# A change to a kernel

A Trainium2 kernel in Tile for eight cores. Each change is traced through the code before it is run; then its result is given, and at the end why.

## The inputs

From the reference program:

~~~python
D_MODEL = 1024
BATCH = 1
SEQ = 1024
DEPTH = 2
HEAD_DIM = 64
EPS = 1e-6
NEG_INF = -1e30
A_HEADS = 8
A_BRANCHES = ((128, 1), (512, 4), (2048, 16))
T5_BUCKETS = 32
T5_MAX_DIST = 1024
B_HEADS = 8
B_Q_RANK = 768
B_KV_RANK = 256
B_NOPE = 64
B_ROPE = 32
B_V = 64
ROPE_BASE = 10000.0
ATTN_BLOCK = 128
C_GROUPS = 8
C_GROUP_W = 64
C_CHUNK = 128
C_WIDTH = C_GROUPS * C_GROUP_W
D_HEADS = 8
GRID_W = 64
NA_ROWS = 8
NA_COLS = 16
FFN_HIDDEN = -(-8 * D_MODEL // (3 * 256)) * 256
A_WIDTH = A_HEADS * HEAD_DIM
D_WIDTH = D_HEADS * HEAD_DIM
EVEN_IN = 3 * A_WIDTH + B_Q_RANK + B_KV_RANK + B_ROPE
EVEN_MIX = A_WIDTH + B_HEADS * B_V
ODD_IN = 2 * C_WIDTH + 3 * D_WIDTH
ODD_MIX = C_WIDTH + D_WIDTH
N_EVEN = (DEPTH + 1) // 2
N_ODD = DEPTH // 2
kernel_name = 'hybrid_dilated_mla_gmlp_natten_encoder'
_drawn_inputs = setup_float32
def setup_float32(seed: int = 0) -> dict:
    key = jax.random.key(0)
    ks = jax.random.split(key, 20)
    def nrm(k, shape, scale):
        return jax.random.normal(k, shape, jnp.float32) * scale
    def gain(k, shape):
        return 1.0 + 0.05 * jax.random.normal(k, shape, jnp.float32)
    return {
        'x': nrm(ks[0], (BATCH, SEQ, D_MODEL), 1.0),
        't5_bias': nrm(ks[1], (T5_BUCKETS, A_HEADS), 0.2),
        'norm_mix': gain(ks[2], (DEPTH, D_MODEL)),
        'norm_ffn': gain(ks[3], (DEPTH, D_MODEL)),
        'ev_w_in': nrm(ks[4], (N_EVEN, D_MODEL, EVEN_IN), D_MODEL ** -0.5),
        'ev_q_gain': gain(ks[5], (N_EVEN, B_Q_RANK)),
        'ev_kv_gain': gain(ks[6], (N_EVEN, B_KV_RANK)),
        'ev_w_uq': nrm(ks[7], (N_EVEN, B_Q_RANK, B_HEADS * (B_NOPE + B_ROPE)), B_Q_RANK ** -0.5),
        'ev_w_ukv': nrm(ks[8], (N_EVEN, B_KV_RANK, B_HEADS * (B_NOPE + B_V)), B_KV_RANK ** -0.5),
        'ev_w_out': nrm(ks[9], (N_EVEN, EVEN_MIX, D_MODEL), EVEN_MIX ** -0.5),
        'od_w_in': nrm(ks[10], (N_ODD, D_MODEL, ODD_IN), D_MODEL ** -0.5),
        'od_v_gain': gain(ks[11], (N_ODD, C_WIDTH)),
        'od_w_s': nrm(ks[12], (N_ODD, C_GROUPS, C_CHUNK, C_CHUNK), C_CHUNK ** -0.5),
        'od_b_s': nrm(ks[13], (N_ODD, C_GROUPS, C_CHUNK), 0.1),
        'od_rpb': nrm(ks[14], (N_ODD, D_HEADS, 2 * NA_ROWS - 1, 2 * NA_COLS - 1), 0.2),
        'od_w_out': nrm(ks[15], (N_ODD, ODD_MIX, D_MODEL), ODD_MIX ** -0.5),
        'ffn_w_gu': nrm(ks[16], (DEPTH, D_MODEL, 2 * FFN_HIDDEN), D_MODEL ** -0.5),
        'ffn_w_down': nrm(ks[17], (DEPTH, FFN_HIDDEN, D_MODEL), FFN_HIDDEN ** -0.5),
        'final_gain': gain(ks[18], (D_MODEL,)),
    }
def setup_float32(seed=0):
    import zlib
    import numpy as np
    out = dict(_drawn_inputs(seed))
    spreads = {}
    factors = {'ev_q_gain': 8.0,
     'ev_kv_gain': 8.0,
     'od_v_gain': 42.95,
     'od_rpb': 46.394,
     't5_bias': 8.0,
     'norm_ffn': 5.379,
     'od_b_s': 21.325}
    for name, (base, spread) in spreads.items():
        noise = np.random.default_rng([zlib.crc32(name.encode()), seed]).standard_normal(out[name].shape)
        drawn = base * np.exp(spread * noise) if base else spread * noise
        out[name] = __import__('jax').numpy.asarray(drawn.astype(out[name].dtype))
    for name, factor in factors.items():
        out[name] = (out[name] * factor).astype(out[name].dtype)
    return out
def setup_inputs():
    return {k: jnp.asarray(v).astype(jnp.bfloat16) for k, v in setup_float32(0).items()}
~~~

## The kernel

This version passes the check below. Parts that the changes do not touch are left out, as marked.

~~~python
import math
import numpy as np
import ml_dtypes
import concourse.bass as bass
from concourse import mybir
BF = mybir.dt.bfloat16
F32 = mybir.dt.float32
HF = mybir.dt.float16
ACT = mybir.ActivationFunctionType
ALU = mybir.AluOpType
AX = mybir.AxisListType
ALL8 = ("core_a", "core_b", "hbm")
EPS = 1e-6
NEG = -1e30
G8 = [list(range(8))]
LNEXP = "natural_log_exp_and_others"
GELU = "gelu_apprx_tanh_and_others"
SILU = "silu_and_others"
def input_shard_spec():
    return {
        "x": (None, ALL8, None),
        "t5_bias": (None, ALL8),
        "od_rpb": (None, ALL8, None, None),
        "ffn_w_down": (None, ALL8, None),
    }
def _t5_bucket(rel):
    nb, max_exact = 16, 8
    n = np.abs(rel)
    large = max_exact + (np.log(np.maximum(n, 1) / max_exact) / math.log(1024 / max_exact) * (nb - max_exact)).astype(np.int64)
    large = np.minimum(large, nb - 1)
    return (rel > 0) * nb + np.where(n < max_exact, n, large)
# ... lines 32 to 41 left out
        hi = lg.astype(ml_dtypes.bfloat16).astype(np.float32)
# ... lines 43 to 45 left out
def _na_masks():
# ... lines 47 to 49 left out
    for rh in range(2):
        for c in range(3):
            for p in range(128):
# ... lines 53 to 55 left out
                for kr in range(12):
                    row = kr + 4 * rh
                    for kc in range(32):
                        col = kbs[c] + kc
                        ok = r0 <= row < r0 + 8 and c0 <= col < c0 + 16
                        m[p, rh * 3 + c, kr * 32 + kc] = 0.0 if ok else NEG
    return m[::-1].copy().astype(ml_dtypes.bfloat16)
def _rope():
    pos = np.arange(1024, dtype=np.float32)
    inv = (1.0 / (np.float32(10000.0) ** (np.arange(0, 32, 2, dtype=np.float32) / np.float32(32)))).astype(np.float32)
    ang = pos[:, None] * inv[None, :]
    return np.concatenate([np.cos(ang), np.sin(ang)], 1).astype(np.float32)
def _rope_t():
    t = _rope().T * np.float32(96.0 ** -0.5)
    cos, sin = t[0:16], t[16:32]
    return np.ascontiguousarray(np.concatenate([cos, cos, -sin, sin], 0)).astype(np.float32)
def kernel(tc, ins, outs):
    nc = tc.nc
    out = outs[0]
    pid = nc.sync.partition_id()
    def dconst(arr, name):
        return nc.inline_tensor(arr, name=name)
    c_id = dconst(np.eye(128, dtype=np.float32).astype(ml_dtypes.bfloat16), "c_id")
    c_flip = dconst(np.eye(128, dtype=np.float32)[::-1].copy().astype(ml_dtypes.bfloat16), "c_flip")
    c_t5 = dconst(_bias_rows(), "c_t5")
    c_na = dconst(_na_masks(), "c_na")
    c_rope = dconst(_rope(), "c_rope")
    c_ropet = dconst(_rope_t(), "c_ropet")
    e8 = np.zeros((8, 512), np.float32)
# ... lines 85 to 87 left out
    d_t5 = nc.dram_tensor("d_t5", [2, 2048], BF)
    d_rpb = nc.dram_tensor("d_rpb", [24, 64], BF)
    with tc.sbuf_pool(name="sb", bufs=1) as sb, tc.sbuf_pool(name="wk", bufs=2) as wk, \
            tc.psum_pool(name="ps", bufs=1) as ps:
        def big(nm):
            return ps.tile([128, 1024], F32, name=nm, tag="big", bufs=3)
        def sm(nm, dt=F32):
            return ps.tile([128, 512 if dt == F32 else 1024], dt, name=nm, tag="sm", bufs=2)
        chain = []
        SYNC = mybir.DependencyInfo(mybir.DependencyClass.Sync, mybir.DependencyReason.DATA)
        def bulk(out, in_, depth=3):
            d = nc.sync.dma_start(out=out, in_=in_)
            if len(chain) >= depth:
                tc.add_manual_dep(d.ins, chain[-depth].ins.name, SYNC, reason="weight stream window")
            chain.append(d)
        last_act, pend = [None], [None]
        ORDER = mybir.DependencyInfo(mybir.DependencyClass.NoSync, mybir.DependencyReason.DATA)
        def act_f(*a, **kw):
            i = nc.scalar.activation(*a, **kw)
            if pend[0] is not None:
                tc.add_manual_dep(i.ins, pend[0].ins.name, ORDER, reason="table set before use")
                pend[0] = None
            last_act[0] = i
            return i
        def set_act(name):
            i = nc.scalar.preload_act_table_set(name)
            if last_act[0] is not None:
                tc.add_manual_dep(i.ins, last_act[0].ins.name, ORDER, reason="table set after last use")
            pend[0] = i
        xs = sb.tile([128, 1024], BF, name="xs")
        nc.sync.dma_start(out=xs[:], in_=ins["x"][0])
        ident = sb.tile([128, 128], BF, name="ident")
        nc.sync.dma_start(out=ident[:], in_=c_id[:, :])
        identh = sb.tile([128, 128], HF, name="identh")
        nc.vector.tensor_copy(identh[:], ident[:])
        WIN = (0, 8, 24, 32)
        selw = sb.tile([128, 256], HF, name="selw")
        for w, ws in enumerate(WIN):
            nc.gpsimd.tensor_copy(selw[:, w * 64:(w + 1) * 64].rearrange("p (r c) -> p r c", r=2), ident[:].rearrange("p (r c) -> p r c", r=2)[:, :, ws:ws + 32])
        flip = sb.tile([128, 128], BF, name="flip")
        nc.sync.dma_start(out=flip[:], in_=c_flip[:, :])
        def bcast(ap, n, nm):
            t = sb.tile([128, n], BF, name=nm, tag="g%d" % max(n, 768), bufs=2 if n == 1024 else 1)
            nc.sync.dma_start(out=t[:], in_=ap.partition_broadcast(128))
            return t
        c5 = sb.tile([34, 4096], BF, name="c5", tag="wo")
        nc.sync.dma_start(out=c5[:], in_=c_t5[:, :])
        t5s = sb.tile([34, 1], BF, name="t5s")
        nc.vector.memset(t5s[:], 1.0)
        nc.sync.dma_start(out=t5s[0:32, :], in_=ins["t5_bias"][:, :])
        g_mix0 = bcast(ins["norm_mix"][0], 1024, "g_mix0")
        cw = sb.tile([128, 8, 1056], BF, name="cw", tag="win")
        w0 = ins["ev_w_in"][0].rearrange("(k p) n -> p k n", p=128)
        for k in range(8):
            bulk(cw[:, k, :], w0[:, k, 1536:2592])
        wA = sb.tile([128, 8, 192], BF, name="wA", tag="sA")
        for i in range(3):
            bulk(wA[:, :, i * 64:(i + 1) * 64], w0[:, :, bass.ds(pid * 64 + i * 512, 64)])
        g_q = bcast(ins["ev_q_gain"][0], 768, "g_q")
        g_kv = bcast(ins["ev_kv_gain"][0], 256, "g_kv")
        rope = sb.tile([128, 32], F32, name="rope")
        nc.sync.dma_start(out=rope[:], in_=c_rope[bass.ds(pid * 128, 128), :])
        wq = sb.tile([128, 6, 128], BF, name="wq", tag="t2c")
        bulk(wq[:, :, 0:96], ins["ev_w_uq"][0].rearrange("(k p) n -> p k n", p=128)[:, :, bass.ds(pid * 96, 96)])
        wkv = sb.tile([128, 2, 128], BF, name="wkv", tag="wkv")
        bulk(wkv[:], ins["ev_w_ukv"][0].rearrange("(k p) n -> p k n", p=128)[:, :, bass.ds(pid * 128, 128)])
        ropet = sb.tile([128, 1024], F32, name="ropet", tag="t9")
        bulk(ropet[64:128, :], c_ropet[:, :])
        eps_t = sb.tile([128, 1], F32, name="eps_t")
        nc.vector.memset(eps_t[:], EPS)
        set_act(LNEXP)
        t5v = sb.tile([1, 4096], BF, name="t5v", tag="wg")
        for hb in range(4):
            p = big("t5p")
            for q in range(2):
                nc.tensor.matmul(p[0:1, q * 512:(q + 1) * 512], t5s[:], c5[:, (hb * 2 + q) * 512:(hb * 2 + q + 1) * 512], start=True, stop=True)
            if hb % 2:
                nc.scalar.copy(t5v[:, hb * 1024:(hb + 1) * 1024], p[0:1, :])
            else:
                nc.vector.tensor_copy(t5v[:, hb * 1024:(hb + 1) * 1024], p[0:1, :])
        nc.gpsimd.dma_start(out=d_t5[:, :].rearrange("a b -> (a b)").unsqueeze(0), in_=t5v[:])
        toep = []
        for i in range(2):
            t = sb.tile([128, 1920], BF, name=f"toep{i}", tag=f"toep{i}")
            nc.gpsimd.dma_start(out=t[:], in_=bass.AP(d_t5, i * 2048, [[1, 128], [1, 1920]]))
            toep.append(t)
        toepn = sb.tile([128, 1920], BF, name="toepn", tag="act")
        def flip_toep():
            for lo, hi in ((0, 1024), (1024, 1920)):
                p = big("tfl")
                for o in range(lo, hi, 512):
                    n = min(512, hi - o)
                    nc.tensor.matmul(p[:, o - lo:o - lo + n], flip[:], toep[0][:, o:o + n], start=True, stop=True)
                if lo:
                    nc.scalar.copy(toepn[:, lo:hi], p[:, 0:hi - lo])
                else:
                    nc.vector.tensor_copy(toepn[:, lo:hi], p[:, 0:hi - lo])
        def rstd(src_parts, n, nm):
            acc = wk.tile([128, len(src_parts)], F32, name="rs_acc", tag="rs_acc", bufs=4)
            for i, s in enumerate(src_parts):
                junk = wk.tile([128, 1024], BF, name="junk", tag="junk", bufs=1)
                act_f(junk[:, 0:s.free_size()], s, ACT.Square, accum_out=acc[:, i:i + 1])
            if len(src_parts) > 1:
                nc.vector.tensor_add(acc[:, 0:1], acc[:, 0:1], acc[:, 1:2])
            r = wk.tile([128, 1], F32, name="rs_r", tag="rs_r", bufs=4)
            act_f(r[:], acc[:, 0:1], ACT.Ln, bias=eps_t[:], scale=1.0 / n)
            act_f(r[:], r[:], ACT.Exp, scale=-0.5)
            return r
        def transposes(src, nblk, dst, nm):
            p = sm("tr", src.dtype)
            idn = ident if src.dtype == BF else identh
            for k in range(nblk):
                nc.tensor.transpose(p[:, k * 128:(k + 1) * 128], src[:, k * 128:(k + 1) * 128], idn[:])
            d = dst.rearrange("p k t -> p (k t)")
            h = nblk * 64
            nc.vector.tensor_copy(d[:, 0:h], p[:, 0:h])
            nc.scalar.copy(d[:, h:2 * h], p[:, h:2 * h])
        def sq_acc(x, lo, hi, acc, i):
            junk = wk.tile([128, 1024], BF, name="junk", tag="junk", bufs=1)
            act_f(junk[:, lo:hi], x[:, lo:hi], ACT.Square, accum_out=acc[:, i:i + 1])
        def rstd_of(acc, n, parts):
            if parts > 1:
                tot = wk.tile([128, 1], F32, name="rs_t", tag="rs_t", bufs=4)
                nc.vector.tensor_reduce(tot[:], acc[:, 0:parts], axis=AX.X, op=ALU.add)
                acc = tot
            r = wk.tile([128, 1], F32, name="rs_r", tag="rs_r", bufs=4)
            act_f(r[:], acc[:, 0:1], ACT.Ln, bias=eps_t[:], scale=1.0 / n)
            act_f(r[:], r[:], ACT.Exp, scale=-0.5)
            return r
        def new_acc():
            return wk.tile([128, 4], F32, name="rs_acc4", tag="rs_acc4", bufs=2)
        def norm_T(xin, r, gain, pieces):
            h = wk.tile([128, 1024], HF, name="h", tag="h", bufs=1)
            p = sm("trn", HF)
            for q in range(2):
                s = slice(q * 512, q * 512 + 512)
                nc.vector.scalar_tensor_tensor(h[:, s], xin[:, s], r[:], gain[:, s], ALU.mult, ALU.mult)
                for k in range(q * 4, q * 4 + 4):
                    nc.tensor.transpose(p[:, k * 128:(k + 1) * 128], h[:, k * 128:(k + 1) * 128], identh[:])
                for j in (2 * q, 2 * q + 1):
                    d = pieces[j].rearrange("p k t -> p (k t)")
                    if j % 2:
                        nc.vector.tensor_copy(d, p[:, j * 256:(j + 1) * 256])
                    else:
                        nc.scalar.copy(d, p[:, j * 256:(j + 1) * 256])
        def new_hT(nm):
            return [wk.tile([128, 2, 128], HF, name=f"hT{j}", tag=f"hT{j}", bufs=1) for j in range(4)]
        def xchg(dst, src, **kw):
            with tc.collective(replica_groups=G8, shared_outs=[dst], sems=1) as cc:
                (recv,) = cc.sems
                inc = cc.remote_dma_broadcast_einops(dst, src, remote_sem=recv, **kw)
                cc.wait_inc(recv, inc, acquire=[dst])
        def a2a(dst, src):
            xchg(dst, src, rearrange="R p S f -> S p R f")
        def attn_s(at, hf):
            qT, kT, dk, bias = at["q"], at["k"], at["dk"], at["bias"]
            mx = wk.tile([128, 4], F32, name="mx", tag="mx", bufs=4)
            for ii in range(4):
                i = hf * 4 + ii
                s = big("S")
                for q in range(2):
                    c = slice(q * 512, q * 512 + 512)
                    nc.tensor.matmul(s[:, c], qT[0:dk, i * 128:(i + 1) * 128], kT[0:dk, c], start=True, stop=True)
                if bias is not None:
                    junk = wk.tile([128, 1024], HF, name="sjunk", tag="sjunk", bufs=1)
                    o = (7 - i) * 128
                    nc.vector.tensor_tensor_reduce(junk[:], s[:], bias[0][:, o:o + 1024], 1.0, -3e38, ALU.add, ALU.max, mx[:, ii:ii + 1])
                else:
                    nc.vector.tensor_reduce(mx[:, ii:ii + 1], s[:], axis=AX.X, op=ALU.max)
            return mx
        def attn_m(at, hf, mx):
            qT, dk = at["q"], at["dk"]
            negb = wk.tile([128, 4], HF, name="negb", tag="negb", bufs=4)
            nc.vector.tensor_scalar(negb[:], mx[:], -1.0, None, ALU.mult)
            p = sm("mrow")
            for i in range(4):
                nc.tensor.matmul(p[0:1, i * 128:(i + 1) * 128], negb[:, i:i + 1], ident[:], start=True, stop=True)
            nc.scalar.copy(qT[dk:dk + 1, hf * 512:(hf + 1) * 512], p[0:1, :])
        def normalize(po, o_lo, dst, src=lambda a: a):
            d_lo = 64 - o_lo
            rec = wk.tile([128, 512], F32, name="rec", tag="rec")
            act_f(rec[o_lo:o_lo + 64, :], po[d_lo:d_lo + 64, :], ACT.Ln)
            act_f(rec[o_lo:o_lo + 64, :], rec[o_lo:o_lo + 64, :], ACT.Exp, scale=-1.0)
            nc.vector.tensor_tensor(dst, src(po[o_lo:o_lo + 64, :]), src(rec[o_lo:o_lo + 64, :]), ALU.mult)
        def attn_out(at, hf, osend):
            qT, kT, dk, bias, vaug, o_lo = at["q"], at["k"], at["dk"], at["bias"], at["v"], at["o_lo"]
            po = sm("po")
            qs = slice(hf * 512, hf * 512 + 512)
            for jp in range(4):
                s = big("St")
                for jj in range(2):
                    j = jp * 2 + jj
                    c = slice(jj * 512, jj * 512 + 512)
                    nc.tensor.matmul(s[:, c], kT[0:dk + 1, j * 128:(j + 1) * 128], qT[0:dk + 1, qs], start=True, stop=bias is None)
                    if bias is not None:
                        o = (7 - j) * 128 + hf * 512
                        nc.tensor.matmul(s[:, c], flip[:], bias[1][:, o:o + 512], start=False, stop=True)
                pT = wk.tile([128, 1024], HF, name="pT", tag="pT", bufs=4)
                act_f(pT[:], s[:], ACT.Exp)
                for jj in range(2):
                    j = jp * 2 + jj
                    nc.tensor.matmul(po[:], vaug[:, j, :], pT[:, jj * 512:(jj + 1) * 512], start=j == 0, stop=j == 7)
            normalize(po, o_lo, osend[o_lo:o_lo + 64, qs])
        acc0 = new_acc()
        sq_acc(xs, 0, 1024, acc0, 0)
        hTp = new_hT("n0")
        norm_T(xs, rstd_of(acc0, 1024, 1), g_mix0, [t[:] for t in hTp])
        hal0 = [sb.tile([128, 8, 256], HF, name=f"hal0_{j}", tag=f"hall{j}") for j in range(4)]
        with tc.collective(replica_groups=G8, shared_outs=[t[:] for t in hal0], sems=4) as cc:
            incs = [cc.remote_dma_broadcast_einops(hal0[j][:], hTp[j][:].rearrange("p k t -> p (k t)"), remote_sem=cc.sems[j], repeat="R p f -> S p R f") for j in range(4)]
            for j in range(4):
                cc.wait_inc(cc.sems[j], incs[j], acquire=[hal0[j][:]])
        h0v = [t[:].rearrange("p r (k t) -> p r k t", k=2) for t in hal0]
        pb = big("pq")
        pq0, pq1, pkv = pb[:, 0:512], pb[:, 512:1024], sm("pkv")[:]
        for k in range(8):
            for p, lo, n in ((pkv, 768, 288), (pq0, 0, 384), (pq1, 384, 384)):
                nc.tensor.matmul(p[:, 0:n], hTp[k // 2][:, k % 2, :], cw[:, k, lo:lo + n], start=k == 0, stop=k == 7)
        cn = sb.tile([128, 1024], HF, name="cn", tag="cn")
        rkv = rstd([pkv[:, 0:256]], 256, "rkv")
        rq = rstd([pq0[:, 0:384], pq1[:, 0:384]], 768, "rq")
        kpe = sb.tile([128, 32], F32, name="kpe")
        nc.vector.tensor_copy(kpe[:], pkv[:, 256:288])
        nc.vector.scalar_tensor_tensor(cn[:, 768:1024], pkv[:, 0:256], rkv[:], g_kv[:], ALU.mult, ALU.mult)
        nc.vector.scalar_tensor_tensor(cn[:, 0:384], pq0[:, 0:384], rq[:], g_q[:, 0:384], ALU.mult, ALU.mult)
        nc.vector.scalar_tensor_tensor(cn[:, 384:768], pq1[:, 0:384], rq[:], g_q[:, 384:768], ALU.mult, ALU.mult)
        kr = sb.tile([128, 4, 16], F32, name="kr")
        kro = sb.tile([128, 32], HF, name="kro")
        k1, k2 = kpe[:, 0:16], kpe[:, 16:32]
        nc.vector.tensor_mul(kr[:, 0, :], k1, rope[:, 0:16])
        nc.vector.tensor_mul(kr[:, 1, :], k2, rope[:, 16:32])
        nc.vector.tensor_mul(kr[:, 2, :], k1, rope[:, 16:32])
        nc.vector.tensor_mul(kr[:, 3, :], k2, rope[:, 0:16])
        nc.vector.tensor_sub(kro[:, 0:16], kr[:, 0, :], kr[:, 1, :])
        nc.vector.tensor_add(kro[:, 16:32], kr[:, 2, :], kr[:, 3, :])
        cT = sb.tile([128, 8, 128], HF, name="cT", tag="t2d")
        transposes(cn[:], 8, cT[:], "cT")
        kpT = sb.tile([96, 128], HF, name="kpT")
        p = sm("trk", HF)
        nc.tensor.transpose(p[0:32, 0:128], kro[:], identh[:])
        nc.vector.tensor_copy(kpT[64:96, :], p[0:32, 0:128])
        qTm = sb.tile([97, 1024], HF, name="qTm", tag="t2a")
        kTm = sb.tile([97, 1024], HF, name="kTm", tag="t2b")
        cal = [sb.tile([128, 8, 256], HF, name=f"cal{j}", tag=f"part{j}") for j in range(4)]
        kpd = kTm[64:96, :].rearrange("p (r t) -> p r t", r=8)
        with tc.collective(replica_groups=G8, shared_outs=[t[:] for t in cal] + [kpd], sems=5) as cc:
            incs = [cc.remote_dma_broadcast_einops(cal[j][:], cT[:, 2 * j:2 * j + 2, :].rearrange("p k t -> p (k t)"), remote_sem=cc.sems[j], repeat="R p f -> S p R f") for j in range(4)]
            incs.append(cc.remote_dma_broadcast_einops(kpd, kpT[64:96, :], remote_sem=cc.sems[4], repeat="R p f -> S p R f"))
            for j in range(4):
                cc.wait_inc(cc.sems[j], incs[j], acquire=[cal[j][:]])
# ... lines 338 to 340 left out
        nc.vector.tensor_copy(wq[:, :, 112:128], wq[:, :, 64:80])
        osend = sb.tile([128, 1024], HF, name="osend", tag="osend")
        mixT = sb.tile([128, 8, 128], HF, name="mixT", tag="t2e")
        flip_toep()
        qTa = sb.tile([65, 1024], HF, name="qTa", tag="qT_a")
        kTa = sb.tile([65, 1024], HF, name="kTa", tag="kT_a")
        nc.vector.memset(kTa[64:65, :], 1.0)
        va = sb.tile([128, 8, 128], HF, name="va", tag="va")
        nc.vector.memset(va[:, :, 64:128], 1.0)
        pA = big("pA")
        for k in range(8):
            for hf in range(2):
                nc.tensor.matmul(pA[:, hf * 512:(hf + 1) * 512].rearrange("p (r t) -> p r t", r=4), wA[:, k, 0:128], h0v[k // 2][:, hf * 4:(hf + 1) * 4, k % 2, :], start=k == 0, stop=k == 7)
        nc.scalar.mul(qTa[0:64, :], pA[0:64, :], 0.125)
        nc.vector.tensor_copy(kTa[0:64, :], pA[64:128, :])
        atA = dict(q=qTa, k=kTa, dk=64, bias=(toepn, toep[1]), v=va, o_lo=0)
        pV = sm("pV")
        for r in range(8):
            for k in range(8):
                nc.tensor.matmul(pV[:, r * 64:(r + 1) * 64], h0v[k // 2][:, r, k % 2, :], wA[:, k, 128:192], start=k == 0, stop=k == 7)
        nc.scalar.copy(va[:, :, 0:64], pV[:].rearrange("p (r f) -> p r f", r=8))
        mA0 = attn_s(atA, 0)
        vm = sb.tile([128, 8, 128], HF, name="vm", tag="t2f")
        nc.vector.memset(vm[:, :, 0:64], 1.0)
        nc.vector.memset(kTm[96:97, :], 1.0)
        pM = big("pM")
        for k in range(6):
            for hf in range(2):
                nc.tensor.matmul(pM[:, hf * 512:(hf + 1) * 512].rearrange("p (r t) -> p r t", r=4), wq[:, k, :], cv[k // 2][:, hf * 4:(hf + 1) * 4, k % 2, :], start=k == 0, stop=k == 5)
        nc.scalar.mul(qTm[0:64, :], pM[0:64, :], 96.0 ** -0.5)
        t1 = sb.tile([96, 1024], HF, name="t1", tag="t4a")
        t2 = sb.tile([96, 1024], HF, name="t2", tag="t4b")
        nc.vector.tensor_tensor(t1[64:96, :], pM[64:96, :], ropet[64:96, :], ALU.mult)
        nc.vector.tensor_tensor(t2[64:96, :], pM[96:128, :], ropet[96:128, :], ALU.mult)
        nc.vector.tensor_tensor(qTm[64:96, :], t1[64:96, :], t2[64:96, :], ALU.add)
        mA1 = attn_s(atA, 1)
        attn_m(atA, 0, mA0)
        pK = big("pK")
        for hf in range(2):
            for k in range(2):
                nc.tensor.matmul(pK[0:64, hf * 512:(hf + 1) * 512].rearrange("p (r t) -> p r t", r=4), wkv[:, k, 0:64], cv[3][:, hf * 4:(hf + 1) * 4, k, :], start=k == 0, stop=k == 1)
        nc.scalar.copy(kTm[0:64, :], pK[0:64, :])
        pV = sm("pVm")
        for r in range(8):
            for k in range(2):
                nc.tensor.matmul(pV[:, r * 64:(r + 1) * 64], cv[3][:, r, k, :], wkv[:, k, 64:128], start=k == 0, stop=k == 1)
        nc.scalar.copy(vm[:, :, 64:128], pV[:].rearrange("p (r f) -> p r f", r=8))
        atM = dict(q=qTm, k=kTm, dk=96, bias=None, v=vm, o_lo=64)
        attn_out(atA, 0, osend)
        attn_m(atA, 1, mA1)
        mM0 = attn_s(atM, 0)
        attn_out(atA, 1, osend)
        attn_m(atM, 0, mM0)
        mM1 = attn_s(atM, 1)
        attn_out(atM, 0, osend)
        attn_m(atM, 1, mM1)
        attn_out(atM, 1, osend)
        a2a(mixT[:], osend[:].rearrange("p (s t) -> p s t", s=8))
        wo0 = sb.tile([128, 8, 1024], BF, name="wo0", tag="wo")
        wsrc = ins["ev_w_out"][0]
        for i in range(2):
            v4 = wsrc[i * 512:(i + 1) * 512, :].rearrange("(h p) d -> p h d", p=64)
            for h in range(0, 8, 4):
                bulk(wo0[i * 64:(i + 1) * 64, h:h + 4, :], v4[:, h:h + 4, :])
        def load_ffn(l):
            wg = sb.tile([128, 8, 704], BF, name=f"wg{l}", tag="wg")
            src = ins["ffn_w_gu"][l].rearrange("(k p) n -> p k n", p=128)
            for k in range(0, 8, 4):
                bulk(wg[:, k:k + 4, 0:352], src[:, k:k + 4, bass.ds(pid * 352, 352)])
                bulk(wg[:, k:k + 4, 352:704], src[:, k:k + 4, bass.ds(pid * 352 + 2816, 352)])
            wd = sb.tile([128, 3, 1024], BF, name=f"wd{l}", tag="wd")
            dsrc = ins["ffn_w_down"][l]
            for k in range(3):
                kw = 128 if k < 2 else 96
                bulk(wd[0:kw, k, :], dsrc[k * 128:k * 128 + kw, :])
            gb = bcast(ins["norm_ffn"][l], 1024, f"g_ffn{l}")
            return wg, wd, gb
        ffw0 = load_ffn(0)
        x1t = sb.tile([128, 1024], F32, name="x1t", tag="xres", bufs=2)
        acc1 = new_acc()
        for q in range(2):
            p = sm("po_")
            c = slice(q * 512, q * 512 + 512)
            for h in range(8):
                nc.tensor.matmul(p[:], mixT[:, h, :], wo0[:, h, c], start=h == 0, stop=h == 7)
            nc.vector.tensor_add(x1t[:, c], p[:], xs[:, c])
            sq_acc(x1t, q * 512, q * 512 + 512, acc1, q)
        def ffn(xin, acc, w, nm):
            wg, wd, gb = w
            hTs = new_hT(nm)
            norm_T(xin, rstd_of(acc, 1024, 2), gb, [t[:] for t in hTs])
            set_act(SILU)
            hall = [sb.tile([128, 8, 256], HF, name=f"hall{j}_" + nm, tag=f"hall{j}") for j in range(4)]
# ... lines 434 to 438 left out
            act = sb.tile([128, 3, 1024], HF, name="act_" + nm, tag="act")
            def gu_mm(p, m, half, k):
                mw = 128 if m < 2 else 96
                for o, off in ((0, 0), (512, 352)):
                    nc.tensor.matmul(p[0:mw, o:o + 512].rearrange("p (r t) -> p r t", r=4), wg[:, k, off + m * 128:off + m * 128 + mw], hv[k // 2][:, half * 4:(half + 1) * 4, k % 2, :], start=k == 0, stop=k == 7)
            def gu_act(p, m, half):
                mw = 128 if m < 2 else 96
                sg = wk.tile([128, 512], HF, name="sg", tag="pT", bufs=4)
                act_f(sg[0:mw, :], p[0:mw, 0:512], ACT.Silu)
                nc.vector.tensor_tensor(act[0:mw, m, half * 512:(half + 1) * 512], p[0:mw, 512:1024], sg[0:mw, :], ALU.mult)
# ... lines 449 to 461 left out
            part = [sb.tile([128, 8, 256], HF, name=f"part{j}_" + nm, tag=f"part{j}") for j in range(4)]
            pin = [sb.tile([128, 8, 256], HF, name=f"pin{j}_" + nm, tag=f"hall{j}") for j in range(4)]
# ... lines 464 to 480 left out
            xo = sb.tile([128, 1024], F32, name="xo_" + nm, tag="xres", bufs=2)
# ... lines 482 to 492 left out
        win1 = sb.tile([128, 8, 2592], BF, name="win1", tag="win")
        w1 = ins["od_w_in"][0].rearrange("(k p) n -> p k n", p=128)
        for lo, hi in ((1024, 2560), (0, 1024)):
# ... lines 496 to 498 left out
        wsr = sb.tile([128, 8, 128], BF, name="wsr", tag="t2c")
        nc.sync.dma_start(out=wsr[:], in_=ins["od_w_s"][0].rearrange("g i j -> i g j"))
        bs = sb.tile([8, 128], BF, name="bs")
        nc.sync.dma_start(out=bs[:], in_=ins["od_b_s"][0])
        e8t = sb.tile([8, 512], BF, name="e8t")
        nc.sync.dma_start(out=e8t[:], in_=c_e8[:, :])
        namask = sb.tile([128, 6, 384], BF, name="namask", tag="toep1")
        nc.sync.dma_start(out=namask[:], in_=c_na[:, :, :])
        rp = sb.tile([24, 64], BF, name="rp")
# ... lines 508 to 510 left out
        nat = sb.tile([128, 16, 48], BF, name="nat", tag="t3")
        for qr in range(8):
            nc.sync.dma_start(out=nat[qr * 16:(qr + 1) * 16, :, :], in_=bass.AP(d_rpb, qr * 64, [[1, 16], [64, 16], [1, 48]]))
        nbias = sb.tile([128, 6, 384], BF, name="nbias", tag="toep0")
# ... lines 515 to 520 left out
        wsT = sb.tile([128, 8, 128], BF, name="wsT", tag="t2d")
        transposes(wsr[:].rearrange("p g j -> p (g j)"), 8, wsT[:], "wsT")
        wo1c = sb.tile([128, 4, 1024], BF, name="wo1c", tag="t9")
# ... lines 524 to 526 left out
        wo1d = sb.tile([64, 8, 1024], BF, name="wo1d", tag="wo")
# ... lines 528 to 534 left out
        sD = sb.tile([128, 8, 192], HF, name="sD", tag="sA")
# ... lines 536 to 543 left out
        rD = sb.tile([128, 8, 192], HF, name="rD", tag="rA")
        a2a(rD[:], sD[:])
        u = sb.tile([128, 512], HF, name="u", tag="va")
        v = sb.tile([128, 512], F32, name="v", tag="t2e")
# ... lines 548 to 553 left out
        st = sb.tile([128, 6], F32, name="st")
        mv = sb.tile([128, 2], F32, name="mv")
        nc.vector.bn_stats(st[:], v[:])
        nc.vector.bn_aggr(mv[:], st[:])
        rv = sb.tile([128, 1], F32, name="rv")
        act_f(rv[:], mv[:, 1:2], ACT.Ln, bias=eps_t[:])
        act_f(rv[:], rv[:], ACT.Exp, scale=-0.5)
        qTd = sb.tile([65, 1024], HF, name="qTd", tag="qT_a")
        kTd = sb.tile([65, 2048], HF, name="kTd", tag="t4b")
        nc.gpsimd.memset(kTd[64:65, :], 1.0)
        vda = sb.tile([128, 16, 128], HF, name="vda", tag="t4a")
# ... lines 565 to 581 left out
        CT = (0, 1, 1, 2)
        negm = sb.tile([128, 8], F32, name="negmD")
        negb = sb.tile([128, 8], HF, name="negbD")
        dsend = sb.tile([64, 1024], HF, name="dsend", tag="t2a")
# ... lines 586 to 602 left out
        vn = sb.tile([128, 512], HF, name="vn", tag="t2f")
# ... lines 604 to 608 left out
        cmix = sb.tile([128, 512], HF, name="cmix", tag="kT_a")
        nc.vector.tensor_tensor(cmix[:], p[:], u[:], ALU.mult)
        cmT = sb.tile([128, 4, 128], HF, name="cmT")
        transposes(cmix[:], 4, cmT[:], "cmT")
        for rh in range(2):
            po = sm("poD")
            for cp in range(2):
# ... lines 616 to 624 left out
                pT = wk.tile([128, 1024], HF, name="pTD", tag="pT", bufs=4)
# ... lines 626 to 634 left out
        dT = sb.tile([64, 8, 128], HF, name="dT", tag="t2b")
        a2a(dT[:], dsend[:].rearrange("p (s t) -> p s t", s=8))
        x3 = sb.tile([128, 1024], F32, name="x3", tag="xres", bufs=2)
# ... lines 638 to 650 left out
        y = [wk.tile([128, 256], BF, name=f"y{j}", tag=f"hT{j}", bufs=1) for j in range(4)]
        yall = [sb.tile([128, 8, 256], BF, name=f"yall{j}", tag=f"part{j}") for j in range(4)]
# ... lines 653 to 663 left out
~~~

## The check

Each version is built for the chip and then run in the instruction-level simulator with its race detector on. The run must end, and the outputs must be finite and agree with the reference within bounds. A version can fail by a data race, a semaphore race, a deadlock, NaN or inf, wrong values, a read of memory that it has not written, or a refusal by the build. The simulator fills memory that was never written with NaN and refuses most reads of bytes that still belong to an earlier tile. Tile gives a tile its slot at its first write; tiles of one tag take their slots in the order in which the code first writes them, while other ready work may be reordered; a deadlock over slots is found when the kernel is built.

## Change 1, to the kernel above

~~~diff
--- before.py
+++ after.py
@@ -93,10 +93,12 @@
             return ps.tile([128, 1024], F32, name=nm, tag="big", bufs=3)
         def sm(nm, dt=F32):
             return ps.tile([128, 512 if dt == F32 else 1024], dt, name=nm, tag="sm", bufs=2)
-        chain = []
+        chain, after = [], [None]
         SYNC = mybir.DependencyInfo(mybir.DependencyClass.Sync, mybir.DependencyReason.DATA)
         def bulk(out, in_, depth=3):
             d = nc.sync.dma_start(out=out, in_=in_)
+            if after[0] is not None:
+                tc.add_manual_dep(d.ins, after[0], SYNC, reason="bulk weights behind the exchange")
             if len(chain) >= depth:
                 tc.add_manual_dep(d.ins, chain[-depth].ins.name, SYNC, reason="weight stream window")
             chain.append(d)
@@ -126,16 +128,21 @@
             nc.gpsimd.tensor_copy(selw[:, w * 64:(w + 1) * 64].rearrange("p (r c) -> p r c", r=2), ident[:].rearrange("p (r c) -> p r c", r=2)[:, :, ws:ws + 32])
         flip = sb.tile([128, 128], BF, name="flip")
         nc.sync.dma_start(out=flip[:], in_=c_flip[:, :])
-        def bcast(ap, n, nm):
-            t = sb.tile([128, n], BF, name=nm, tag="g%d" % max(n, 768), bufs=2 if n == 1024 else 1)
-            nc.sync.dma_start(out=t[:], in_=ap.partition_broadcast(128))
+        def bcast(ap, n, nm, late=True):
+            t = sb.tile([128, n], BF, name=nm, tag="g%d" % n, bufs=2 if n == 1024 else 1)
+            if late:
+                bulk(t[:], ap.partition_broadcast(128), depth=2)
+            else:
+                nc.sync.dma_start(out=t[:], in_=ap.partition_broadcast(128))
             return t
+        g_mix0 = bcast(ins["norm_mix"][0], 1024, "g_mix0", late=False)
         c5 = sb.tile([34, 4096], BF, name="c5", tag="wo")
         nc.sync.dma_start(out=c5[:], in_=c_t5[:, :])
         t5s = sb.tile([34, 1], BF, name="t5s")
         nc.vector.memset(t5s[:], 1.0)
         nc.sync.dma_start(out=t5s[0:32, :], in_=ins["t5_bias"][:, :])
-        g_mix0 = bcast(ins["norm_mix"][0], 1024, "g_mix0")
+        rope = sb.tile([128, 32], F32, name="rope")
+        nc.sync.dma_start(out=rope[:], in_=c_rope[bass.ds(pid * 128, 128), :])
         cw = sb.tile([128, 8, 1056], BF, name="cw", tag="win")
         w0 = ins["ev_w_in"][0].rearrange("(k p) n -> p k n", p=128)
         for k in range(8):
@@ -143,10 +150,8 @@
         wA = sb.tile([128, 8, 192], BF, name="wA", tag="sA")
         for i in range(3):
             bulk(wA[:, :, i * 64:(i + 1) * 64], w0[:, :, bass.ds(pid * 64 + i * 512, 64)])
+        g_kv = bcast(ins["ev_kv_gain"][0], 256, "g_kv")
         g_q = bcast(ins["ev_q_gain"][0], 768, "g_q")
-        g_kv = bcast(ins["ev_kv_gain"][0], 256, "g_kv")
-        rope = sb.tile([128, 32], F32, name="rope")
-        nc.sync.dma_start(out=rope[:], in_=c_rope[bass.ds(pid * 128, 128), :])
         wq = sb.tile([128, 6, 128], BF, name="wq", tag="t2c")
         bulk(wq[:, :, 0:96], ins["ev_w_uq"][0].rearrange("(k p) n -> p k n", p=128)[:, :, bass.ds(pid * 96, 96)])
         wkv = sb.tile([128, 2, 128], BF, name="wkv", tag="wkv")
@@ -156,32 +161,6 @@
         eps_t = sb.tile([128, 1], F32, name="eps_t")
         nc.vector.memset(eps_t[:], EPS)
         set_act(LNEXP)
-        t5v = sb.tile([1, 4096], BF, name="t5v", tag="wg")
-        for hb in range(4):
-            p = big("t5p")
-            for q in range(2):
-                nc.tensor.matmul(p[0:1, q * 512:(q + 1) * 512], t5s[:], c5[:, (hb * 2 + q) * 512:(hb * 2 + q + 1) * 512], start=True, stop=True)
-            if hb % 2:
-                nc.scalar.copy(t5v[:, hb * 1024:(hb + 1) * 1024], p[0:1, :])
-            else:
-                nc.vector.tensor_copy(t5v[:, hb * 1024:(hb + 1) * 1024], p[0:1, :])
-        nc.gpsimd.dma_start(out=d_t5[:, :].rearrange("a b -> (a b)").unsqueeze(0), in_=t5v[:])
-        toep = []
-        for i in range(2):
-            t = sb.tile([128, 1920], BF, name=f"toep{i}", tag=f"toep{i}")
-            nc.gpsimd.dma_start(out=t[:], in_=bass.AP(d_t5, i * 2048, [[1, 128], [1, 1920]]))
-            toep.append(t)
-        toepn = sb.tile([128, 1920], BF, name="toepn", tag="act")
-        def flip_toep():
-            for lo, hi in ((0, 1024), (1024, 1920)):
-                p = big("tfl")
-                for o in range(lo, hi, 512):
-                    n = min(512, hi - o)
-                    nc.tensor.matmul(p[:, o - lo:o - lo + n], flip[:], toep[0][:, o:o + n], start=True, stop=True)
-                if lo:
-                    nc.scalar.copy(toepn[:, lo:hi], p[:, 0:hi - lo])
-                else:
-                    nc.vector.tensor_copy(toepn[:, lo:hi], p[:, 0:hi - lo])
         def rstd(src_parts, n, nm):
             acc = wk.tile([128, len(src_parts)], F32, name="rs_acc", tag="rs_acc", bufs=4)
             for i, s in enumerate(src_parts):
@@ -239,23 +218,20 @@
                 cc.wait_inc(recv, inc, acquire=[dst])
         def a2a(dst, src):
             xchg(dst, src, rearrange="R p S f -> S p R f")
-        def attn_s(at, hf):
+        def s_block(at, i, mx):
             qT, kT, dk, bias = at["q"], at["k"], at["dk"], at["bias"]
-            mx = wk.tile([128, 4], F32, name="mx", tag="mx", bufs=4)
-            for ii in range(4):
-                i = hf * 4 + ii
-                s = big("S")
-                for q in range(2):
-                    c = slice(q * 512, q * 512 + 512)
-                    nc.tensor.matmul(s[:, c], qT[0:dk, i * 128:(i + 1) * 128], kT[0:dk, c], start=True, stop=True)
-                if bias is not None:
-                    junk = wk.tile([128, 1024], HF, name="sjunk", tag="sjunk", bufs=1)
-                    o = (7 - i) * 128
-                    nc.vector.tensor_tensor_reduce(junk[:], s[:], bias[0][:, o:o + 1024], 1.0, -3e38, ALU.add, ALU.max, mx[:, ii:ii + 1])
-                else:
-                    nc.vector.tensor_reduce(mx[:, ii:ii + 1], s[:], axis=AX.X, op=ALU.max)
-            return mx
-        def attn_m(at, hf, mx):
+            s = big("S")
+            for q in range(2):
+                c = slice(q * 512, q * 512 + 512)
+                nc.tensor.matmul(s[:, c], qT[0:dk, i * 128:(i + 1) * 128], kT[0:dk, c], start=True, stop=True)
+            m = mx[:, i % 4:i % 4 + 1]
+            if bias is not None:
+                junk = wk.tile([128, 1024], HF, name="sjunk", tag="sjunk", bufs=1)
+                o = (7 - i) * 128
+                nc.vector.tensor_tensor_reduce(junk[:], s[:], bias[0][:, o:o + 1024], 1.0, -3e38, ALU.add, ALU.max, m)
+            else:
+                nc.vector.tensor_reduce(m, s[:], axis=AX.X, op=ALU.max)
+        def m_row(at, hf, mx):
             qT, dk = at["q"], at["dk"]
             negb = wk.tile([128, 4], HF, name="negb", tag="negb", bufs=4)
             nc.vector.tensor_scalar(negb[:], mx[:], -1.0, None, ALU.mult)
@@ -269,25 +245,42 @@
             act_f(rec[o_lo:o_lo + 64, :], po[d_lo:d_lo + 64, :], ACT.Ln)
             act_f(rec[o_lo:o_lo + 64, :], rec[o_lo:o_lo + 64, :], ACT.Exp, scale=-1.0)
             nc.vector.tensor_tensor(dst, src(po[o_lo:o_lo + 64, :]), src(rec[o_lo:o_lo + 64, :]), ALU.mult)
-        def attn_out(at, hf, osend):
-            qT, kT, dk, bias, vaug, o_lo = at["q"], at["k"], at["dk"], at["bias"], at["v"], at["o_lo"]
-            po = sm("po")
+        def st_block(at, hf, jp):
+            qT, kT, dk, bias = at["q"], at["k"], at["dk"], at["bias"]
             qs = slice(hf * 512, hf * 512 + 512)
-            for jp in range(4):
-                s = big("St")
-                for jj in range(2):
-                    j = jp * 2 + jj
-                    c = slice(jj * 512, jj * 512 + 512)
-                    nc.tensor.matmul(s[:, c], kT[0:dk + 1, j * 128:(j + 1) * 128], qT[0:dk + 1, qs], start=True, stop=bias is None)
-                    if bias is not None:
-                        o = (7 - j) * 128 + hf * 512
-                        nc.tensor.matmul(s[:, c], flip[:], bias[1][:, o:o + 512], start=False, stop=True)
-                pT = wk.tile([128, 1024], HF, name="pT", tag="pT", bufs=4)
-                act_f(pT[:], s[:], ACT.Exp)
-                for jj in range(2):
-                    j = jp * 2 + jj
-                    nc.tensor.matmul(po[:], vaug[:, j, :], pT[:, jj * 512:(jj + 1) * 512], start=j == 0, stop=j == 7)
-            normalize(po, o_lo, osend[o_lo:o_lo + 64, qs])
+            s = big("St")
+            for jj in range(2):
+                j = jp * 2 + jj
+                c = slice(jj * 512, jj * 512 + 512)
+                nc.tensor.matmul(s[:, c], kT[0:dk + 1, j * 128:(j + 1) * 128], qT[0:dk + 1, qs], start=True, stop=bias is None)
+                if bias is not None:
+                    o = (7 - j) * 128 + hf * 512
+                    nc.tensor.matmul(s[:, c], flip[:], bias[1][:, o:o + 512], start=False, stop=True)
+            pT = wk.tile([128, 1024], HF, name="pT", tag="pT", bufs=4)
+            act_f(pT[:], s[:], ACT.Exp)
+            return pT
+        def pv_block(at, jp, po, pT):
+            for jj in range(2):
+                j = jp * 2 + jj
+                nc.tensor.matmul(po[:], at["v"][:, j, :], pT[:, jj * 512:(jj + 1) * 512], start=j == 0, stop=j == 7)
+        def phase(out_job, max_job):
+            mx = wk.tile([128, 4], F32, name="mx", tag="mx", bufs=4) if max_job else None
+            po = sm("po") if out_job else None
+            pts = []
+            for step in ("S0", "S1", "T0", "S2", "T1", "P0", "S3", "T2", "P1", "M", "T3", "P2", "P3"):
+                n = int(step[1:] or 0)
+                if step[0] == "S" and max_job:
+                    s_block(max_job[0], max_job[1] * 4 + n, mx)
+                elif step == "M" and max_job:
+                    m_row(max_job[0], max_job[1], mx)
+                elif step[0] == "T" and out_job:
+                    pts.append(st_block(out_job[0], out_job[1], n))
+                elif step[0] == "P" and out_job:
+                    pv_block(out_job[0], n, po, pts[n])
+            if out_job:
+                at, hf = out_job
+                o = at["o_lo"]
+                normalize(po, o, osend[o:o + 64, hf * 512:(hf + 1) * 512])
         acc0 = new_acc()
         sq_acc(xs, 0, 1024, acc0, 0)
         hTp = new_hT("n0")
@@ -298,6 +291,32 @@
             for j in range(4):
                 cc.wait_inc(cc.sems[j], incs[j], acquire=[hal0[j][:]])
         h0v = [t[:].rearrange("p r (k t) -> p r k t", k=2) for t in hal0]
+        t5v = sb.tile([1, 4096], BF, name="t5v", tag="wg")
+        for hb in range(4):
+            p = big("t5p")
+            for q in range(2):
+                nc.tensor.matmul(p[0:1, q * 512:(q + 1) * 512], t5s[:], c5[:, (hb * 2 + q) * 512:(hb * 2 + q + 1) * 512], start=True, stop=True)
+            if hb % 2:
+                nc.scalar.copy(t5v[:, hb * 1024:(hb + 1) * 1024], p[0:1, :])
+            else:
+                nc.vector.tensor_copy(t5v[:, hb * 1024:(hb + 1) * 1024], p[0:1, :])
+        nc.gpsimd.dma_start(out=d_t5[:, :].rearrange("a b -> (a b)").unsqueeze(0), in_=t5v[:])
+        toep = []
+        for i in range(2):
+            t = sb.tile([128, 1920], BF, name=f"toep{i}", tag=f"toep{i}")
+            nc.gpsimd.dma_start(out=t[:], in_=bass.AP(d_t5, i * 2048, [[1, 128], [1, 1920]]))
+            toep.append(t)
+        toepn = sb.tile([128, 1920], BF, name="toepn", tag="act")
+        def flip_toep():
+            for lo, hi in ((896, 1920), (0, 896)):
+                p = big("tfl")
+                for o in range(lo, hi, 512):
+                    n = min(512, hi - o)
+                    nc.tensor.matmul(p[:, o - lo:o - lo + n], flip[:], toep[0][:, o:o + n], start=True, stop=True)
+                if lo:
+                    nc.scalar.copy(toepn[:, lo:hi], p[:, 0:hi - lo])
+                else:
+                    nc.vector.tensor_copy(toepn[:, lo:hi], p[:, 0:hi - lo])
         pb = big("pq")
         pq0, pq1, pkv = pb[:, 0:512], pb[:, 512:1024], sm("pkv")[:]
         for k in range(8):
@@ -325,7 +344,7 @@
         kpT = sb.tile([96, 128], HF, name="kpT")
         p = sm("trk", HF)
         nc.tensor.transpose(p[0:32, 0:128], kro[:], identh[:])
-        nc.vector.tensor_copy(kpT[64:96, :], p[0:32, 0:128])
+        ct_done = nc.vector.tensor_copy(kpT[64:96, :], p[0:32, 0:128])
         qTm = sb.tile([97, 1024], HF, name="qTm", tag="t2a")
         kTm = sb.tile([97, 1024], HF, name="kTm", tag="t2b")
         cal = [sb.tile([128, 8, 256], HF, name=f"cal{j}", tag=f"part{j}") for j in range(4)]
@@ -341,7 +360,6 @@
         nc.vector.tensor_copy(wq[:, :, 112:128], wq[:, :, 64:80])
         osend = sb.tile([128, 1024], HF, name="osend", tag="osend")
         mixT = sb.tile([128, 8, 128], HF, name="mixT", tag="t2e")
-        flip_toep()
         qTa = sb.tile([65, 1024], HF, name="qTa", tag="qT_a")
         kTa = sb.tile([65, 1024], HF, name="kTa", tag="kT_a")
         nc.vector.memset(kTa[64:65, :], 1.0)
@@ -359,7 +377,8 @@
             for k in range(8):
                 nc.tensor.matmul(pV[:, r * 64:(r + 1) * 64], h0v[k // 2][:, r, k % 2, :], wA[:, k, 128:192], start=k == 0, stop=k == 7)
         nc.scalar.copy(va[:, :, 0:64], pV[:].rearrange("p (r f) -> p r f", r=8))
-        mA0 = attn_s(atA, 0)
+        flip_toep()
+        phase(None, (atA, 0))
         vm = sb.tile([128, 8, 128], HF, name="vm", tag="t2f")
         nc.vector.memset(vm[:, :, 0:64], 1.0)
         nc.vector.memset(kTm[96:97, :], 1.0)
@@ -373,8 +392,6 @@
         nc.vector.tensor_tensor(t1[64:96, :], pM[64:96, :], ropet[64:96, :], ALU.mult)
         nc.vector.tensor_tensor(t2[64:96, :], pM[96:128, :], ropet[96:128, :], ALU.mult)
         nc.vector.tensor_tensor(qTm[64:96, :], t1[64:96, :], t2[64:96, :], ALU.add)
-        mA1 = attn_s(atA, 1)
-        attn_m(atA, 0, mA0)
         pK = big("pK")
         for hf in range(2):
             for k in range(2):
@@ -386,22 +403,19 @@
                 nc.tensor.matmul(pV[:, r * 64:(r + 1) * 64], cv[3][:, r, k, :], wkv[:, k, 64:128], start=k == 0, stop=k == 1)
         nc.scalar.copy(vm[:, :, 64:128], pV[:].rearrange("p (r f) -> p r f", r=8))
         atM = dict(q=qTm, k=kTm, dk=96, bias=None, v=vm, o_lo=64)
-        attn_out(atA, 0, osend)
-        attn_m(atA, 1, mA1)
-        mM0 = attn_s(atM, 0)
-        attn_out(atA, 1, osend)
-        attn_m(atM, 0, mM0)
-        mM1 = attn_s(atM, 1)
-        attn_out(atM, 0, osend)
-        attn_m(atM, 1, mM1)
-        attn_out(atM, 1, osend)
+        phase((atA, 0), (atA, 1))
+        phase((atA, 1), (atM, 0))
+        phase((atM, 0), (atM, 1))
+        phase((atM, 1), None)
         a2a(mixT[:], osend[:].rearrange("p (s t) -> p s t", s=8))
         wo0 = sb.tile([128, 8, 1024], BF, name="wo0", tag="wo")
         wsrc = ins["ev_w_out"][0]
+        after[0] = ct_done.ins.name
         for i in range(2):
             v4 = wsrc[i * 512:(i + 1) * 512, :].rearrange("(h p) d -> p h d", p=64)
             for h in range(0, 8, 4):
                 bulk(wo0[i * 64:(i + 1) * 64, h:h + 4, :], v4[:, h:h + 4, :])
+        after[0] = None
         def load_ffn(l):
             wg = sb.tile([128, 8, 704], BF, name=f"wg{l}", tag="wg")
             src = ins["ffn_w_gu"][l].rearrange("(k p) n -> p k n", p=128)
~~~

### Trace

1. The diff, hunk by hunk.
   - `bulk`: gains an optional Sync dependency on `after[0]`.
   - `bcast`: tag goes from `"g%d" % max(n, 768)` to `"g%d" % n`; late loads go through `bulk(..., depth=2)`. `g_mix0` moves up.
   - `rope` moves up; `g_kv` and `g_q` swap order.
   - The t5 block (`t5v`, `toep`, `toepn`, `flip_toep`) moves behind the first exchange; flip ranges become `((896, 1920), (0, 896))`.
   - `attn_s`, `attn_m`, `attn_out` are split into `s_block`, `m_row`, `st_block`, `pv_block`, driven by `phase`. PSUM tags "big" (3) and "sm" (2), SBUF tags "pT", "mx", "negb", "sjunk".
   - `ct_done` names the `kpT` copy. `flip_toep()` moves behind the `va` copy.
   - The call sequence becomes five `phase` calls.
   - `after[0]` is set around the `wo0` loads.

2. `bulk`. `after[0]` is None until `after[0] = ct_done.ins.name`, and None again after four `wo0` loads. `ct_done` is the vector copy into `kpT[64:96, :]`, traced long before. Could the wait close a cycle? `wo0` first needs tag "wo" from `c5`, read only by the t5 matmuls; none of those depends on `wo0`. It closes forward.

3. `bcast` late loads. `bulk(t[:], ..., depth=2)` waits for `chain[-2]`, always an earlier DMA. "g1024" has 2 slots: `g_mix0`, then `g_ffn0`, then later gains as earlier ones are released. Each release hangs on a norm traced before. No cycle is visible.

4. `g_kv` and `g_q`. Before, both took "g768" with bufs=1, so `g_kv` waited for `g_q` to be released. Now "g256" and "g768" are distinct, so that wait goes and is not needed: the bytes are distinct.

5. Is there space for the new tags? The old tag rule folded every small gain into one 1536-byte slot, which looks like saving space. Bytes per partition, largest tile per tag, small tiles padded to 32:
   - xs 2048, ident 256, identh 256, selw 512, flip 256: 3328.
   - g1024 4096, g768 1536, wo 16384, t5s 32: 25376.
   - win (`win1`, 8×2592×2) 41472, sA 3072, rope 128, t2c 2048, wkv 512: 72608.
   - t9 (`wo1c`) 8192, eps_t 32, wg 11264: 92096.
   - toep0 4608, toep1 4608, act 6144: 107456.
   - wk: rs_acc 128, junk 2048, rs_r 128, rs_t 128, rs_acc4 64, h 2048, hT0-3 2048, mx 128, negb 128, sjunk 2048, rec 4096, pT 8192, together 21184: 128640.
   - hall0-3 16384, part0-3 16384: 161408.
   - cn 2048, kpe 128, kr 256, kro 64, t2d 2048, kpT 256: 166208.
   - t2a, t2b, osend, t2e, qT_a, kT_a, va, t2f, 2048 each: 182592.
   - t4a 4096, t4b 4096, wd 6144, xres 8192: 205120.
   - bs 256, e8t 1024, rp 128, t3 1536, rA 3072: 211136.
   - st, mv, rv, negmD, negbD 160, cmT 1024: 212320.

6. The limit. The Trainium skill's SBUF page gives 224 KiB active less 16 KiB of descriptor scratch, about 208 KiB usable. The kernel before the change therefore has at most about 500 bytes free on the printed tags alone, less whatever the left-out lines allocate.

7. The growth. Tag "g256" adds 512 bytes: 212832, with almost nothing left. The input `od_v_gain` has width 512 and scales `v` along the free axis in `vn = sb.tile([128, 512], ...)`, so it needs a partition broadcast. The line that loads it is left out; if it uses `bcast(..., 512, ...)`, its tag was "g768" and is now "g512", adding 1024 bytes: 213856, which is about 1,000 over. No hunk removes a tag or shrinks the largest tile of one: `c5`, `t5v`, `rope`, `pT` and `mx` keep their sizes. Even without the 512-wide gain, even a small hidden allocation would overflow. So the space is either over the limit or within a few bytes of it.

8. The moved t5 block. `t5v` still first-writes tag "wg" before `wg0`, `toepn` still precedes `act_`, and `toep0`/`toep1` precede `nbias`/`namask`. `c5` and `t5s` are loaded ahead of the matmuls. The write to `d_t5` is followed by reads of it on gpsimd, as before the move; the tracked DRAM tensor carries that dependency.

9. `flip_toep`. For (896, 1920) the pieces are 896..1408 and 1408..1920, at columns 0 and 512 of `p`, one bank each. For (0, 896): 512 and 384 columns. The copies cover 0..1920 completely. The first `s_block` reads `toepn[:, 896:1920]` at i=0, o=896, after the call.

10. `phase`. For "M", `int("" or 0)` is 0. `mx` columns 0 to 3 are written by S0..S3, all before "M". `pts[0]` is appended at T0 before P0; P3 follows T3. The "sm" order is `po` (P0), then `mrow` (M): two slots, while `pVm` is released by its copy. `mrow` is released by a scalar copy that does not wait for `po`. "big" takes S0, S1, T0, S2 in turn, each freed by its own reduce or Exp. "pT" has 4 slots for 4 tiles.

11. Maxima row. `phase(None, (atA, 0))` writes row 64 of `qTa`, half 0, before `phase((atA, 0), (atA, 1))` reads it in `st_block`. Half 1 is written at that phase's "M" and read in the next. For `atM`, half 0 is written in the third phase and half 1 in the fourth, read in the fifth. `kTm` row 96 and `vm` ones are set before. `osend` exists as a closure name before the first call. Values stay the same.

12. Weighing. The ordering and data flow of the interleaving hold; its riskiest point, `po` against `mrow` in "sm", is closed by bufs=2. What stands out is SBUF: 212320 bytes printed against about 212,800, with two previously shared gains given tags of their own. One adds 512 bytes for certain, the other probably 1024. The forecast is that the build finds no room for the pool; the uncertainty is the unseen loading of `od_v_gain` and the exact limit.

Verdict before the run: the build refuses it (chance of passing: 33 in 100).

### Result

The version was refused by the build.

~~~text
ValueError: Not enough space for pool "wk" with 20.6875 kb per partition, max_allocated=0 in MemoryType.SB. There was 19.6875 kb per partition left
Pool allocated at kernel.py:108
~~~

## Trying a fix

Step 7 found it. Pool "wk" asks for 20.6875 kb, the 21184 bytes of step 5; 19.6875 kb remained, 1024 bytes short. Tag "g256" adds 512; "g512", likely used by od_v_gain, adds 1024. Small gains must again cost no extra slots.

~~~diff
--- before.py
+++ after.py
@@ -130,5 +130,5 @@
         nc.sync.dma_start(out=flip[:], in_=c_flip[:, :])
         def bcast(ap, n, nm, late=True):
-            t = sb.tile([128, n], BF, name=nm, tag="g%d" % n, bufs=2 if n == 1024 else 1)
+            t = sb.tile([128, n], BF, name=nm, tag="t3" if n == 256 else "g%d" % max(n, 768), bufs=2 if n == 1024 else 1)
             if late:
                 bulk(t[:], ap.partition_broadcast(128), depth=2)
~~~

The gain tags return to their old total: `g_kv` borrows "t3", whose slot `nat` already sizes at 1536 bytes, and a 512-wide gain shares "g768". `g_kv` and `g_q` keep separate bytes. `nat` is written long after the last read of `g_kv`, so its wait points forward. Risks are an unseen early user of "t3" and a fault elsewhere in the reordering that the refusal hid; steps 9 to 11 make the latter unlikely. Chance of passing: 84 in 100.

The patched version passed the check.

The run confirms that the tag expression was the fault; the patched version was not run on a chip. The patch cures it for the check. It gives up the separate slot of a 512-wide gain, which likely waits for `g_q`; that load is left out. "Small gains must again cost no extra slots" is too strong: 1024 bytes freed anywhere in the SBUF pools would also make them fit, for example by giving `cn` the tag "osend", if no left-out line uses tag "cn".

## Why change 1 failed

The message gives the limit: a pool must fit in what the pools before it leave. Without `offset=`, tiles share slots only within a tag, so every new tag adds its bytes to its pool even where the tiles are small. Before the change, `max(n, 768)` put all gains narrower than 1024 into one slot of 1536 bytes. The version before the change fitted, so "g256" alone cannot make up the shortage; that "g512" is the other part is likely, since no line prints it.

On a chip. The build refuses this version, so no program exists and nothing reaches a chip.

The trace in hindsight. The forecast of a refusal was right. Steps 5 to 7 decided it: the printed tags, the limit, and the two tags added beside "g768".

Step 7 rested on the left-out load of `od_v_gain`; the result supports its guess, because 512 bytes of growth could not be 1024 short after a version that fitted. Its overshoot counts the printed tags and the guessed "g512" only.

The lines that steps 2 and 8 to 11 follow, and the "g1024" loads of step 3, also stand in the patched version, which passed.

To carry over. When a change rewrites the expression that forms a pool tag, list which tiles shared a slot under the old tag, and add each new tag's bytes to the total wherever SBUF is within a few KiB of full.
